# A change to a kernel

A Trainium2 kernel in raw Bass. Each change is traced through the code before it is run; then its result is given, and at the end why.

## The inputs

From the reference program:

~~~python
D_MODEL = 1024
BATCH = 1
SEQ = 1024
DEPTH = 1
N_META = 16
RWKV_HEADS = 8
HEAD_SIZE = 64
RWKV_WIDTH = RWKV_HEADS * HEAD_SIZE
CONV_GROUPS = 8
CONV_WIDTH = D_MODEL // 2
CONV_K = 3
DECAY_LORA = 64
AAA_LORA = 64
GATE_LORA = 128
N_EXPERTS = 32
TOP_K = 4
D_FF = D_MODEL
SWIGLU_ALPHA = 1.702
SWIGLU_LIMIT = 7.0
MOE_BLOCK = 128
NORM_EPS = 1e-5
LNX_EPS = 64e-5
IN_COLS = 3 * RWKV_WIDTH + 3 * CONV_WIDTH + 2 * D_MODEL
kernel_name = "hybrid_rwkv7_shortconv_moe_block"
_drawn_inputs = setup_inputs
def setup_inputs(seed: int = 0) -> dict:
    key = jax.random.key(seed)
    ks = iter(jax.random.split(key, 48))
    f32 = jnp.float32
    R, C, D = RWKV_WIDTH, CONV_WIDTH, D_MODEL
    def nrm(shape, scale):
        return scale * jax.random.normal(next(ks), shape, f32)
    def uni(shape):
        return jax.random.uniform(next(ks), shape, f32, 0.2, 0.8)
    n = jnp.arange(R, dtype=f32) / (R - 1)
    w0_base = (-6.5 + 5.0 * n ** 0.85)[None, :]
    return {
        "x": nrm((BATCH, SEQ, D), 1.0),
        "meta_tokens": nrm((N_META, D), 1.0),
        "ln1_g": 1.0 + nrm((DEPTH, D), 0.01),
        "w_in": nrm((DEPTH, D, IN_COLS), D ** -0.5),
        "mu_r": uni((DEPTH, R)),
        "mu_k": uni((DEPTH, R)),
        "mu_v": uni((DEPTH, R)),
        "mu_w": uni((DEPTH, D)),
        "mu_a": uni((DEPTH, D)),
        "mu_g": uni((DEPTH, D)),
        "w0": w0_base + nrm((DEPTH, R), 0.1),
        "w_w1": nrm((DEPTH, D, DECAY_LORA), D ** -0.5),
        "w_w2": nrm((DEPTH, DECAY_LORA, R), 0.1 * DECAY_LORA ** -0.5),
        "a0": nrm((DEPTH, R), 0.1),
        "w_a1": nrm((DEPTH, D, AAA_LORA), D ** -0.5),
        "w_a2": nrm((DEPTH, AAA_LORA, R), AAA_LORA ** -0.5),
        "w_g1": nrm((DEPTH, D, GATE_LORA), D ** -0.5),
        "w_g2": nrm((DEPTH, GATE_LORA, R), GATE_LORA ** -0.5),
        "k_k": 0.85 + nrm((DEPTH, R), 0.05),
        "k_a": 1.0 + nrm((DEPTH, R), 0.05),
        "r_k": nrm((DEPTH, R), 0.1),
        "lnx_g": 1.0 + nrm((DEPTH, R), 0.01),
        "lnx_b": nrm((DEPTH, R), 0.01),
        "w_o_rwkv": nrm((DEPTH, R, D), R ** -0.5),
        "conv_w": nrm((DEPTH, CONV_K, C), CONV_K ** -0.5),
        "w_o_conv": nrm((DEPTH, C, D), C ** -0.5),
        "w_o": nrm((DEPTH, D, D), D ** -0.5),
        "ln2_g": 1.0 + nrm((DEPTH, D), 0.01),
        "w_router": nrm((DEPTH, D, N_EXPERTS), D ** -0.5),
        "b_router": nrm((DEPTH, N_EXPERTS), 0.01),
        "w_e_gate": nrm((DEPTH, N_EXPERTS, D, D_FF), D ** -0.5),
        "b_e_gate": nrm((DEPTH, N_EXPERTS, D_FF), 0.01),
        "w_e_up": nrm((DEPTH, N_EXPERTS, D, D_FF), D ** -0.5),
        "b_e_up": nrm((DEPTH, N_EXPERTS, D_FF), 0.01),
        "w_e_down": nrm((DEPTH, N_EXPERTS, D_FF, D), D_FF ** -0.5),
        "b_e_down": nrm((DEPTH, N_EXPERTS, D), 0.01),
        "lnf_g": 1.0 + nrm((D,), 0.01),
    }
def setup_inputs(seed=0):
    import zlib
    import numpy as np
    out = dict(_drawn_inputs(seed))
    spreads = {}
    factors = {'mu_w': 8.0,
     'w_w1': 6.143,
     'w_w2': 4.264,
     'lnx_g': 13.944,
     'lnx_b': 13.353,
     'b_e_gate': 23.103,
     'b_e_up': 29.151,
     'b_e_down': 53.166,
     'lnf_g': 154.469,
     'ln2_g': 3.18,
     'b_router': 2.936}
    for name, (base, spread) in spreads.items():
        noise = np.random.default_rng([zlib.crc32(name.encode()), seed]).standard_normal(out[name].shape)
        drawn = base * np.exp(spread * noise) if base else spread * noise
        out[name] = jnp.asarray(drawn.astype(out[name].dtype))
    for name, factor in factors.items():
        out[name] = (out[name] * factor).astype(out[name].dtype)
    return out
~~~

## The kernel

This version passes the check below. Parts that the changes do not touch are left out, as marked.

~~~python
from contextlib import ExitStack
import concourse.bass as bass
from concourse import mybir
class Plan:
    def __init__(self, nc, at):
        self.nc, self.at = nc, at
    def __call__(self, name, shape, dt=mybir.dt.float32):
        size = 4
        for n in shape[1:]:
            size *= n
        t = self.nc.alloc_sbuf_tensor_at(name, shape, dt, offset=self.at)
        self.at += (size + 31) // 32 * 32
        return t[(slice(None),) * len(shape)]
def mixing_program(nc, ctx, a, bank, keep, shared):
# ... lines 15 to 22 left out
    TOK = 1040
    NT = 10
    TP = TOK // NT
    KT = D // 128
    RW = 512
    NJ = RW // 128
    HS = 64
    NCH = 4
    CH = TOK // NCH
# ... lines 32 to 34 left out
    L = 52
    LP = 64
    NC = TOK // L
# ... lines 38 to 45 left out
    def sem(name):
        return ctx.enter_context(nc.semaphore(name))
    ident, eps_t, h_all, zero_out, wo_add = shared['ident'], shared['eps_t'], shared['h_all'], shared['zero_out'], shared['wo_add']
    epsx_t = keep("epsx_t", [128, 1])
    dz = keep("dz", [128, 8])
    ones_t = keep("ones_t", [128, 1])
    START = shared['start']
    wk = Plan(nc, START)
    AT = wk("AT", [128, NU, 4, L])
    ATf = AT.rearrange("p u m t -> p u (m t)")
    mxt = wk("mxt", [128, NC, HS])
    np_ = wk("np_", [128, NC, HS])
    S = wk("S", [128, NC, HS])
    wk.at = max(wk.at, START + 33280)
    Tw = wk("Tw", [128, NU, LP])
    U = Plan(nc, START + 33280)("U", [128, NU, HS])
    wk.at += 4 * NU * LP
    Rw = wk("Rw", [128, NU, LP])
    Tm, Rm = Tw[:, :, 0:L], Rw[:, :, 0:L]
    wk.at += 4 * NU * LP
    P1 = wk("P1", [128, 2, UB, LP])
    wk.at += 3328 - 4 * 2 * UB * LP
    Vt = wk("Vt", [128, NP, 128])
    Bt = wk("Bt", [128, NP, 128])
    Kt = wk("Kt", [128, NP, 128])
# ... lines 71 to 76 stand in the diff
    pb = pr("pb", [128, 3, TOK + 2])
    r_t = pr("r_t", [128, TOK])
    k_t = pr("k_t", [128, TOK])
# ... lines 80 to 85 left out
    kk = pr("kk", [128, TOK])
    tmp = pr("tmp", [128, TOK])
    nrm = pr("nrm", [128, TOK])
# ... lines 89 to 118 left out
    xnT = com("xnT", [128, KT, TOK])
    yg = com("yg", [128, NJ, TOK])
    ring_at = com.at
    ring = com("ring", [128, 3, KT, 128])
    bones = com("bones", [128, 128])
# ... lines 124 to 133 left out
    lg = com("lg", [128, TOK])
# ... lines 135 to 137 left out
    wg2j = com("wg2j", [128, 128])
    v_t = com("v_t", [128, NC, LP])
    rkb = com("rkb", [128, TOK])
    y_t = com("y_t", [128, TOK])
    ar = com("ar", [128, 2, NC, LP])
# ... lines 143 to 166 left out
    shared.update(mT=mT, wo_hi=wo_hi, wo_raw=wo_raw, wo_lo=wo_lo, m_hi=m_hi, m_lo=m_lo, WO_EARLY=WO_EARLY,
                  after_hi=wk.at + 4 * KT * D, after_wo=wo.at, rt_end=early_at)
# ... lines 169 to 174 left out
    assert at == 84
    JV = {name: i for i, name in enumerate(('mu_r', 'mu_k', 'mu_v', 'w0', 'a0', 'k_k', 'k_a', 'r_k', 'lnx_g', 'lnx_b'))}
    def pj(name):
# ... lines 178 to 185 stand in the diff
    for i in range(len(STEPS) + 1):
        if i < len(STEPS):
            PE_J.append(('P',) + STEPS[i])
        if 1 <= i <= len(STEPS):
            PE_J.append(('D',) + STEPS[i - 1])
        if i in XA_AFTER:
            PE_J.append(('xa', XA_AFTER.index(i)))
# ... lines 193 to 203 stand in the diff
    DVE_J = (['k_d', 'k', 'kkr'] + [('cs', c) for c in range(NC)]
             + ['csx', 'km', 'kmod', 'nmax', 'nrec', 'kk', 'at', 'ba', 'bh', 'kh', 'pc', 'r_d', 'r', 'rkb', 'rt', 'v_d', 'v']
             + [x for u in range(NP) for x in [('A', u)] + ([('T', 0, (u - 7) // 2)] if u in (7, 9) else [])])
    for i in range(len(STEPS) + 1):
# ... lines 208 to 211 left out
        if i >= 1:
            DVE_J.append(('R',) + STEPS[i - 1])
            if STEPS[i - 1][0] < LEVELS - 1:
# ... lines 215 to 222 stand in the diff
        def __init__(self, sem, labels):
            self.sem, self.labels, self.next = sem, {x: i for i, x in enumerate(labels)}, 0
            assert len(self.labels) == len(labels)
        def done(self, eng, label, j, passed=None):
            eng.wait_ge(self.sem, j * len(self.labels) + self.labels[label] + 1)
            if passed is not None:
                eng.sem_inc(passed, 1)
        def mark(self, ins, label):
            assert self.labels[label] == self.next, label
            self.next = (self.next + 1) % len(self.labels)
            ins.then_inc(self.sem, 1)
    pe_j = Order(sem("pe_j"), PE_J)
    act_j = Order(sem("act_j"), ACT_J)
    dve_j = Order(sem("dve_j"), DVE_J)
# ... lines 237 to 242 left out
    ring_in = [sem(f"ring_in{s}") for s in range(3)]
# ... lines 244 to 266 left out
    pe_passed = sem("pe_passed")
# ... lines 268 to 270 left out
    ring_hi_done = sem("ring_hi_done")
    ring_lo_done = sem("ring_lo_done")
# ... lines 273 to 278 stand in the diff
        return w[:, bass.ds(c0, n)].rearrange("(k p) c -> p k c", p=128)
    def x_tile(t):
# ... lines 281 to 283 left out
    def on_sync(sp):
# ... lines 285 to 291 left out
        def load(i, c0):
            sp.dma_start(ring[:, i, :, :], cols(w_in, c0)).then_inc(ring_in[i], 16)
# ... lines 294 to 302 left out
        with sp.Fori(0, NJ - 1) as j:
            sp.wait_ge(k_ps, j * NCH + NCH)
            sp.sem_inc(sp_passed, 1)
# ... lines 306 to 309 left out
        sp.wait_ge(k_ps, NJ * NCH)
# ... lines 311 to 314 left out
        with sp.Fori(0, NJ - 1) as j:
            for i in range(3):
                sp.wait_ge(conv_ps, j * 12 + 4 * i + 4)
                sp.sem_inc(sp_passed, 1)
# ... lines 319 to 333 left out
        with sp.Fori(0, KT // 2 - 1) as dd:
            for s, (into, arrived) in enumerate(((ring, ring_in), (ring2, ring2_in))):
                sp.wait_ge(gate_ps, dd * 8 + 4 * s + 4)
                sp.sem_inc(sp_passed, 1)
# ... lines 338 to 345 left out
    def on_gpsimd(pool):
# ... lines 347 to 385 left out
        for c in range(NCH):
            pool.wait_ge(xnT_done, 2 * min(NT, -(-CH * (c + 1) // TP)))
# ... lines 388 to 390 left out
            if first:
                nc.gpsimd.tensor_scalar(dx[:, 0, :, 0:1], xnT[:, :, 0:1], -1.0, None, ALU.mult).then_inc(dx_done, 1)
            nc.gpsimd.tensor_tensor(dx[:, c % 2, :, first:], xnT[:, :, CH * c + first - 1:CH * (c + 1) - 1],
                                    xnT[:, :, CH * c + first:CH * (c + 1)], ALU.subtract).then_inc(dx_done, 1)
# ... lines 395 to 402 left out
        with pool.Fori(0, NJ) as j:
            pool.wait_ge(col_free, j + 1)
            pool.sem_inc(pool_passed, 1)
# ... lines 406 to 418 left out
                                                    ALU.add), ('R0', b))
            pe_j.done(pool, ('g', NCH - 1), j, pool_passed)
# ... lines 421 to 426 stand in the diff
        for t in range(NT):
            act.wait_ge(x_got[t], 16 * len(x_tile(t)))
# ... lines 429 to 433 left out
            nc.scalar.activation(rstd[:, t:t + 1], ss[:, t:t + 1], ACT.Sqrt, bias=eps_t[0:TP, :], scale=1.0 / D
                                 ).then_inc(std0_done, 1)
# ... lines 436 to 441 stand in the diff
            nc.scalar.activation(lw[0:64, t], bank[c % 2][0:64, 0:CH], ACT.Tanh).then_inc(lora_done, 1)
# ... lines 443 to 455 stand in the diff
                pe_j.done(act, ('z', c), j)
                act_j.mark(nc.scalar.activation(sg[:, CH * c:CH * (c + 1)], bank[c % 2][:, 0:CH], ACT.Sigmoid,
                                                bias=pj('w0')), ('z', c))
                act_j.mark(nc.scalar.activation(a_t[:, CH * c:CH * (c + 1)], bank[6 + c % 2][:, 0:CH], ACT.Sigmoid,
# ... lines 460 to 476 stand in the diff
            q = 0
            for x in TA:
                for g, (g0, g1) in enumerate(evac_groups()):
# ... lines 480 to 487 left out
                    act_j.mark(nc.scalar.activation(dst, src, ACT.Copy), ('t', x, g))
                    q += 1
            for g, (g0, g1) in enumerate(((0, 8), (8, 16), (16, 20))):
# ... lines 491 to 496 stand in the diff
                    act_j.mark(nc.scalar.activation(by_pair(x1t, g, e)[:, :, 0:L], bank[4 - 2 * g + e][:, 0:5 * L].rearrange(
                        "p (c n) -> p c n", n=L), ACT.Copy), ('xc', g, e))
            for g in range(5):
# ... lines 500 to 505 stand in the diff
                    act_j.mark(nc.scalar.activation(by_pair(y_t.rearrange("p (c t) -> p c t", t=L), g, e),
                                                    bank[Y_BANK[g][e]][:, 0:5 * L].rearrange("p (c t) -> p c t", t=L), ACT.Copy),
                               ('y', g, e))
# ... lines 509 to 518 stand in the diff
        def weights_hi(i, arrived):
            act.wait_ge(ring_in[i], arrived)
            nc.scalar.activation(ring_hi[:, i, :, :], ring[:, i, :, :], ACT.Copy).then_inc(ring_hi_done, 1)
        def weights2_hi(i, arrived):
            act.wait_ge(ring2_in[i], arrived)
            nc.scalar.activation(ring2_hi[i][:, :, :], ring2[:, i, :, :], ACT.Copy).then_inc(ring2_hi_done, 1)
# ... lines 525 to 542 left out
        def gate_steps(dd, last):
            for s in range(2):
                for c in range(NCH):
# ... lines 546 to 548 left out
                    for m in range(2):
                        nc.scalar.activation(gt[:, b, m, :], bank[4 * b + m][:, 0:256], ACT.Sigmoid).then_inc(gate_sig, 1)
# ... lines 551 to 558 left out
    def on_vector(dve):
        def xnT_copy(t):
            dve.wait_ge(xnT_ps, t + 1)
            for h in range(2):
                nc.vector.tensor_tensor(xnT[:, 4 * h:4 * h + 4, TP * t:TP * (t + 1)],
                                        bank[2 * (t % 2) + h][:, 0:4 * TP].rearrange("p (k t) -> p k t", k=4),
                                        vec[:, VEC['ln1_g'] + 4 * h:VEC['ln1_g'] + 4 * h + 4].unsqueeze(2).to_broadcast(
                                            [128, 4, TP]), ALU.mult).then_inc(xnT_done, 1)
        nc.vector.memset(eps_t[:, :], EPS).then_inc(dve_c, 1)
# ... lines 568 to 573 stand in the diff
        for t in range(NT):
            dve.wait_ge(std0_done, t + 1)
            nc.vector.reciprocal(rstd[:, t:t + 1], rstd[:, t:t + 1]).then_inc(rstd0_done, 1)
# ... lines 577 to 598 left out
        def tt(label, out, a_, b_, op):
            dve_j.mark(nc.vector.tensor_tensor(out, a_, b_, op), label)
        def stt(label, out, in0, s, in1, op0, op1):
            dve_j.mark(nc.vector.scalar_tensor_tensor(out=out, in0=in0, scalar=s, in1=in1, op0=op0, op1=op1), label)
        def chunks(x):
            return x.rearrange("p (c t) -> p c t", t=L)
        with dve.Fori(0, NJ) as j:
            nc.vector.memset(pb[:, :, 0:2], 0.0).then_inc(pbz, 1)
# ... lines 607 to 614 stand in the diff
                dve_j.done(dve, x + '_d', j)
                stt(x, dst, dst, pj('mu_' + x), new, ALU.mult, ALU.add)
            pool_j.done(dve, 'vj', j)
            shift_mix('k', k_t[:, :])
            dve_j.done(dve, 'k', j)
            dve_j.mark(nc.vector.tensor_scalar(kk[:, :], k_t[:, :], pj('k_k'), None, ALU.mult), 'kkr')
            for c in range(NC):
                act_j.done(dve, ('z', min(NCH - 1, (L * (c + 1) - 1) // CH)), j)
# ... lines 623 to 695 left out
            dve_j.mark(nc.vector.tensor_copy(S[:, 1, :], np_[:, 0, :]), ('S', 0))
# ... lines 697 to 700 left out
            for g in range(2):
                pe_j.done(dve, ('u', g), j)
                for h in range(2):
                    tt(('u', g, h), U.rearrange("p (c h) n -> p c h n", h=2)[:, 5 * g:5 * g + 5, h, :],
# ... lines 705 to 716 stand in the diff
            tt('yn', y_t[:, :], y_t[:, :], nrm[:, :], ALU.mult)
            dve_j.done(dve, 'yn', j)
            dve_j.mark(nc.vector.tensor_scalar(y_t[:, :], y_t[:, :], pj('lnx_g'), pj('lnx_b'), ALU.mult, ALU.add), 'yaff')
            dve_j.done(dve, 'yaff', j)
            tt('ysum', y_t[:, :], y_t[:, :], kk[:, :], ALU.add)
            dve_j.done(dve, 'ysum', j)
            for c in range(NCH):
                pe_j.done(dve, ('g', c), j)
                tt(('yg', c), yg[:, bass.ds(j, 1), CH * c:CH * (c + 1)].rearrange("p a t -> p (a t)"),
                   bank[(0, 1, 6, 7)[c]][:, 0:CH], y_t[:, CH * c:CH * (c + 1)], ALU.mult)
            nc.vector.memset(dz[:, 0:1], 0.0).then_inc(col_free, 1)
# ... lines 728 to 740 left out
        dve.wait_ge(k_ps, NCH * (NJ + 1))
# ... lines 742 to 746 left out
        nc.vector.memset(dz[:, 1:2], 0.0).then_inc(conv_step, 6)
# ... lines 748 to 765 left out
        nc.vector.memset(dz[:, 2:3], 0.0).then_inc(gate_mul, 6)
# ... lines 767 to 785 left out
    def on_tensor(pe):
# ... lines 787 to 798 left out
        def mm(ps, lhsT, rhs, start=True, stop=True):
            return nc.tensor.matmul(ps, lhsT, rhs, start=start, stop=stop)
        def hp(h):
            return slice(HS * h, HS * (h + 1))
        def ep(e):
# ... lines 804 to 816 stand in the diff
            if c >= 2:
                pe.wait_ge(lora_done, 3 * (c - 1))
            pe.wait_ge(mix_done, 2 * c + 1)
            for k in range(KT):
                mm(bank[b][0:64, 0:CH], lraw[:, k, 0:64], xmix[:, b, 0, k, :], k == 0, k == KT - 1)
                ins = mm(bank[b][64:128, 0:CH], lraw[:, k, 64:128], xmix[:, b, 1, k, :], k == 0, k == KT - 1)
            ins.then_inc(lora_ps, 1)
            pe.wait_ge(mix_done, 2 * c + 2)
            for k in range(KT):
# ... lines 826 to 831 stand in the diff
            for c in range(NCH):
                if c >= 2:
# ... lines 834 to 854 stand in the diff
                if x in 'kv':
                    dve_j.done(pe, 'kh' if x == 'k' else 'v', j)
                for g, (g0, g1) in enumerate(evac_groups()):
                    if q >= 2:
                        act_j.done(pe, ('t', TA[(q - 2) // 3], (q - 2) % 3), j)
                    for c in range(g0, g1):
                        src = dict(v=v_t, b=bh, k=kh)[x][:, 2 * c:2 * c + 2, :] if x != 'a' else ar[:, 0, 2 * c:2 * c + 2, :]
# ... lines 862 to 889 left out
            for i in range(len(STEPS) + 1):
                if i < len(STEPS):
                    l, b = STEPS[i]
                    dve_j.done(pe, ('T', l - 1, b), j, pe_passed)
                    if i >= 2:
                        dve_j.done(pe, ('P',) + STEPS[i - 2], j, pe_passed)
                    for m in range(UB):
                        for e in range(2):
                            ins = mm(bank[2 + i % 2][ef(e), L * m:L * (m + 1)], ATf[ep(e), UB * b + m, 0:LP], Tm[ep(e), UB * b + m, :])
                    pe_j.mark(ins, ('P', l, b))
                if 1 <= i <= len(STEPS):
                    l, b = STEPS[i - 1]
                    dve_j.done(pe, ('P', l, b), j, pe_passed)
                    for m in range(UB):
                        for e in range(2):
                            ins = mm(bank[4 + (i - 1) % 2][ef(e), L * m:L * (m + 1)], P1[ep(e), (i - 1) % 2, m, :], Rm[ep(e), UB * b + m, :])
# ... lines 906 to 911 stand in the diff
                for q in range(5 * g, 5 * g + 5):
                    for h in range(2):
                        for e in range(2):
                            ins = mm(bank[4 - 2 * g + e][hp(h), L * (q - 5 * g):L * (q - 5 * g + 1)], X[ep(e), 2 * q + h, 0:HS],
                                     Rm[ep(e), 2 * q + h, :])
                pe_j.mark(ins, ('xc', g))
            for g in range(5):
                if g >= 2:
                    act_j.done(pe, ('xb', g - 2), j, pe_passed)
                for m in range(4):
                    u = 4 * g + m
                    for e in range(2):
                        ins = mm(bank[6 + g % 2][ef(e), 128 * m:128 * (m + 1)], Rw[ep(e), u, :], X[ep(e), u, :])
                pe_j.mark(ins, ('xb', g))
            act_j.done(pe, ('xb', 4), j, pe_passed)
            for g in range(2):
                for q in range(5 * g, 5 * g + 5):
                    for h in range(2):
                        for e in range(2):
                            ins = mm(bank[2 + 2 * g + e][hp(h), HS * (q % 5):HS * (q % 5 + 1)], X[ep(e), 2 * q + h, 0:HS], Bt[ep(e), q, hp(h)])
# ... lines 932 to 941 left out
            def y_at(c, h):
                q, e = c // 2, c % 2
                return bank[Y_BANK[q // 5][e]][hp(h), L * (q % 5):L * (q % 5 + 1)]
            for c in range(NC):
                q, e = c // 2, c % 2
                for h in range(2):
                    mm(y_at(c, h), Vt[ep(e), q, hp(h)], AT[ep(e), 2 * q + h, 3, :], q % 5 == 0, False)
            for c in range(1, NC - 1):
                dve_j.done(pe, ('S', c - 1), j, pe_passed)
# ... lines 951 to 959 stand in the diff
                        for h in range(2):
                            ins = mm(bank[2 + 2 * g + h][ef(e), HS * (q % 5):HS * (q % 5 + 1)], x1t[hp(h), 2 * q + e, :], S[hp(h), 2 * q + e, :])
                pe_j.mark(ins, ('u', g))
            for c in range(NC):
                for h in range(2):
                    ins = mm(y_at(c, h), S[hp(h), c, :], ar[hp(h), 1, c, 0:L], False, False)
            pe_j.mark(ins, 'yS')
            pe_j.done(pe, 'yS', j, pe_passed)
            dve_j.done(pe, ('u', 1, 1), j, pe_passed)
            for g in range(2):
                for q in range(5 * g, 5 * g + 5):
                    for h in range(2):
                        for e in range(2):
# ... lines 973 to 999 stand in the diff
            mm(ps, w_hi, xm_lo[:, t[0], t[1]], False, False)
            return mm(ps, w_lo, xm_hi[:, t[0], t[1]], False, stop)
# ... lines 1002 to 1015 left out
        def gate_steps(dd):
            for s in range(2):
                if s == 0:
                    pe.wait_ge(ring_in[2], dd * 32 + 32 + 32 * NJ)
# ... lines 1020 to 1043 left out
def experts_program(nc, ctx, a, bank, shared, out):
# ... lines 1045 to 1051 left out
    TOK = 1024
    NT = 8
    TP = TOK // NT
    KT = D // 128
    E = 32
# ... lines 1057 to 1071 left out
    ident, eps_t, h_all, zero_out, wo_add = shared['ident'], shared['eps_t'], shared['h_all'], shared['zero_out'], shared['wo_add']
# ... lines 1073 to 1076 left out
    def sem(name):
        return ctx.enter_context(nc.semaphore(name))
# ... lines 1079 to 1111 left out
    lg = rt("lg", [TP, 2, E])
# ... lines 1113 to 1119 left out
    before = rt("before", [TP, NT + 1, E])
# ... lines 1121 to 1244 left out
    pe_passed = sem("pe_passed_e")
# ... lines 1246 to 1271 left out
    def on_sync(sp):
# ... lines 1273 to 1291 left out
        def load(e_reg, n, j, wide):
# ... lines 1293 to 1296 left out
            sp.sem_inc(sp_passed, 1)
# ... lines 1298 to 1316 left out
        sp.sem_inc(sp_passed, 1)
        sp.wait_ge(y_out[1], n_wide * 32 + 32)
        sp.sem_inc(sp_passed, 1)
# ... lines 1320 to 1327 left out
        for s in range(NRAW):
            sp.wait_ge(raw_in[s], rounds * (16 * NPIECE // NRAW) + 16)
            sp.sem_inc(sp_passed, 1)
    def on_gpsimd(pool):
# ... lines 1332 to 1383 left out
        def gather(r, wide):
# ... lines 1385 to 1390 left out
            pool.sem_inc(pool_passed, 1)
# ... lines 1392 to 1396 left out
            if wide:
                pool.wait_ge(idx_in[1], r * 64 + 64)
                pool.sem_inc(pool_passed, 1)
# ... lines 1400 to 1426 left out
        for first, last, wide in ((0, n_wide, True), (n_wide, rounds, False)):
            with pool.Fori(first, last) as r:
                pool.wait_ge(y_out[0], r * 16 + 16)
                pool.wait_ge(y_out[1], r * 32 + 32 if wide else n_wide * 32 + 32)
                pool.sem_inc(pool_passed, 1)
                nc.gpsimd.tensor_copy(slot_t, mid_t).then_inc(slot_kept, 1)
                if wide:
# ... lines 1434 to 1436 left out
                    pool.sem_inc(pool_passed, 1)
# ... lines 1438 to 1444 left out
                pool.sem_inc(pool_passed, 1)
# ... lines 1446 to 1451 left out
                pool.sem_inc(pool_passed, 1)
                if wide:
                    pool.wait_ge(ov_used, r * NPIECE + 10)
                    pool.sem_inc(pool_passed, 1)
# ... lines 1456 to 1458 left out
                else:
# ... lines 1460 to 1462 left out
                    pool.sem_inc(pool_passed, 1)
                    get_biases(r + 1, False)
                pool.wait_ge(y_read[0], r * 2 + 4)
                pool.sem_inc(pool_passed, 1)
                nc.gpsimd.indirect_dma_start(out=h_d, out_offset=bass.IndirectOffsetOnAxis(ap=slot_t[:, 0:1], axis=0),
                                             in_=y_rows, in_offset=None, compute_op=ALU.add).then_inc(y_out[0], 16)
                if wide:
                    pool.wait_ge(y_read[1], r * 2 + 4)
                    pool.sem_inc(pool_passed, 1)
# ... lines 1472 to 1476 left out
        pool.sem_inc(pool_passed, 1)
    def on_scalar(act):
        def gate_exp(u):
            act.wait_ge(gexp_in, u + 1)
            nc.scalar.activation(gates[:, u, :], gates[:, u, :], ACT.Exp).then_inc(gexp_done, 1)
        def split_m_hi(t):
            if t >= 2:
                act.wait_ge(wo_ps, 2 * (t - 1))
            nc.scalar.activation(m_hi[:, t % 2, :, :], mT[:, :, TP * t:TP * (t + 1)], ACT.Copy).then_inc(wo_m_hi_done, 1)
        def split_wo_hi(q):
# ... lines 1487 to 1492 left out
            nc.scalar.activation(wo_hi[:, q // KT, q % KT, :], wo_raw(q), ACT.Copy).then_inc(wo_m_hi_done, 1)
# ... lines 1494 to 1500 left out
        for t in range(NT + 1):
            if t == 3:
                act.wait_ge(bias_in, 48)
                nc.scalar.activation(bias_hi, bias_rows, ACT.Copy).then_inc(bias_hi_done, 1)
                act.wait_ge(pool_const, 9)
                nc.scalar.activation(kind_row, kind_f, ACT.Copy).then_inc(kind_done, 1)
                nc.scalar.activation(kind_ov, kind_f[:, :, 0:OV], ACT.Copy).then_inc(kind_done, 1)
            if t >= 1:
# ... lines 1509 to 1512 left out
                for h in range(2):
                    nc.scalar.activation(hnT[:, u % 2, 4 * h:4 * h + 4, :],
                                         bank[4 + h][:, 0:4 * TP].rearrange("p (k t) -> p k t", k=4),
                                         ACT.Copy).then_inc(hnT_done, 1)
# ... lines 1517 to 1535 left out
        def split_hi(n, use, j):
            act.wait_ge(raw_in[j % NRAW], use)
            act.wait_ge(piece_used, n + 1)
            nc.scalar.activation(w_hi[:, j % NRING, :, :], raw_piece(j), ACT.Copy).then_inc(hi_done, 1)
        def x_hi_part(r, f, wide):
            act.wait_ge(xT_ps[f], r + 1)
            if f < 2:
                tx = x_bank(f, wide)[:, :].rearrange("p (k s) -> p k s", k=4)
                nc.scalar.activation(x_hi[:, 4 * f:4 * f + 4, :], tx, ACT.Copy).then_inc(xhi_done[f], 1)
            else:
                nc.scalar.activation(x_ov, tx_ps[:, 0:KT * OV].rearrange("p (k s) -> p k s", k=KT), ACT.Copy).then_inc(xov_done, 1)
        def a_hi_part(r, h):
            act.wait_ge(aT_ps[0], r * 2 + h + 2)
            nc.scalar.activation(a_hi[:, 4 * h:4 * h + 4, :], ta_ps[:, :].rearrange("p (k s) -> p k s", k=4),
                                 ACT.Copy).then_inc(ahi_done, 1)
        def a_ov_part(r, h):
            act.wait_ge(aT_ps[1], r * 2 + h + 2)
            nc.scalar.activation(a_ov[:, 4 * h:4 * h + 4, :], ta_ps[:, 0:128].rearrange("p (c s) -> p c s", c=4),
                                 ACT.Copy).then_inc(aov_done, 1)
# ... lines 1555 to 1619 left out
    def on_vector(dve):
# ... lines 1621 to 1630 left out
        def choose(u):
            dve.wait_ge(logit_ps, u + 1)
            nc.vector.tensor_tensor(lg[:, u % 2, :], bank[6 + u % 2][0:TP, 0:E], br_b, ALU.add).then_inc(lg_read, 1)
# ... lines 1634 to 1818 left out
    def on_tensor(pe):
        def project_out(t, n):
            if n == 0:
                pe.wait_ge(wo_m_lo_done, WO_SPLITS['m', t])
            if t >= 2:
                pe.wait_ge(wo_add, 2 * (t - 2) + n + 1)
            ps = bank[2 * (t % 2) + n][0:TP, :]
            for k in range(KT):
                if t == 0:
                    pe.wait_ge(wo_m_lo_done, WO_SPLITS['w', KT * n + k])
                nc.tensor.matmul(ps, m_hi[:, t % 2, k, :], wo_hi[:, n, k, :], start=k == 0, stop=False)
                nc.tensor.matmul(ps, m_hi[:, t % 2, k, :], wo_lo(KT * n + k), start=False, stop=False)
                ins = nc.tensor.matmul(ps, m_lo[:, t % 2, k, :], wo_hi[:, n, k, :], start=False, stop=k == KT - 1)
            ins.then_inc(wo_ps, 1)
# ... lines 1833 to 1939 left out
        for first, last, wide in ((0, n_wide, True), (n_wide, rounds, False)):
# ... lines 1941 to 2003 left out
            if wide:
# ... lines 2005 to 2007 left out
                pe.sem_inc(pe_passed, 1)
    return on_sync, on_gpsimd, on_scalar, on_vector, on_tensor
def program(nc, a, out):
    f32 = mybir.dt.float32
    u32 = mybir.dt.uint32
    TOK, D, E, TOPK, ROWS = 1024, 1024, 32, 4, 128
    TP, NT = 128, 8
    MAXR = (TOK * TOPK + E * (ROWS - 1)) // ROWS + 2
    with ExitStack() as ctx:
        bank = [ctx.enter_context(nc.psum_tensor(f"bank{i}", [128, 512], f32)) for i in range(8)]
# ... lines 2018 to 2028 left out
        shared['zero_out'] = ctx.enter_context(nc.semaphore("zero_out"))
        for name in ("wo_add", "gate_mul"):
            shared[name] = ctx.enter_context(nc.semaphore(name))
        shared["h_in"] = [ctx.enter_context(nc.semaphore(f"h_in{n}")) for n in range(NT // 2)]
        shared["wo_in"] = [ctx.enter_context(nc.semaphore(f"wo_in{n}")) for n in range(3)]
        empty_rows = [hn_d[TOK:TOK + ROWS, :]]
        shared.update(hn_d=hn_d, h_d=h_d, slot_d=slot_d, slots=slots, bias_d=bias_d, rounds=MAXR, empty_rows=empty_rows,
                      zeroed=16 * len(empty_rows))
# ... lines 2037 to 2086 left out
~~~

## The check

Each version is built for the chip and then run in the instruction-level simulator with its race detector on. The run must end, and the outputs must be finite and agree with the reference within bounds. A version can fail by a data race, a semaphore race, a deadlock, NaN or inf, wrong values, a read of memory that it has not written, or a refusal by the build. The simulator fills memory that was never written with NaN and refuses most reads of bytes that still belong to an earlier tile.

## Change 1, to the kernel above

~~~diff
--- before.py
+++ after.py
@@ -71,6 +71,7 @@
     X = wk("X", [128, NU, 128])
     full_at = wk.at
     x1t = wk("x1t", [128, NC, LP])
+    pbk = wk("pbk", [128, TOK + 2])
     wk.at = START + 94784
     full = Plan(nc, full_at)("patterns", [128, LEVELS + 2, 128])
     pr = Plan(nc, START)
@@ -178,8 +179,8 @@
         return vj[:, JV[name]:JV[name] + 1]
     TA = 'bkav'
     Y_BANK = ((0, 1), (6, 7))
-    PE_J = ([('z', c) for c in range(NCH)] + [('p', 'r', 0), ('p', 'r', 1)] + [('n', c) for c in range(NCH)]
-            + [('p', 'r', 2), ('p', 'r', 3)] + [('p', 'v', c) for c in range(NCH)] + [('t', x, g) for x in TA for g in range(3)]
+    PE_J = ([('z', c) for c in range(NCH)] + [('p', 'r', 3)] + [('n', c) for c in range(NCH)]
+            + [('p', 'v', c) for c in range(NCH)] + [('t', x, g) for x in TA for g in range(3)]
             + [('A', g) for g in range(NP)])
     STEPS = [(l, b) for l in range(1, LEVELS) for b in range(NB)]
     XA_AFTER = (1, 3, 4)
@@ -193,11 +194,10 @@
     PE_J += ([('xc', g) for g in range(2)] + [('xb', g) for g in range(5)]
              + [('m', g) for g in range(2)] + [('nn', g) for g in range(2)] + [('s', c) for c in range(1, NC - 1)]
              + [('u', g) for g in range(2)] + ['yS'] + [('y', g) for g in range(2)]
-             + [('bs', c) for c in range(NCH)] + [('g', c) for c in range(NCH)]
-             + [('mean', c) for c in range(NCH)] + [('var', c) for c in range(NCH)])
-    ACT_J = ([('p', 'k', c) for c in range(NCH)] + [(x, c) for c in range(NCH) for x in 'za'] + ['sq', 'E1', 'E2', 'E0', ('p', 'r', 0), ('p', 'r', 1)]
-             + [('n', c) for c in range(NCH)] + [('p', 'r', 2), ('p', 'r', 3), ('p', 'v', 0), ('p', 'v', 1)]
-             + [('p', 'v', 2), ('p', 'v', 3)] + [('t', x, g) for x in TA for g in range(3)]
+             + [('mean', c) for c in range(NCH)] + [('bs', c) for c in range(NCH)]
+             + [('var', c) for c in range(NCH)] + [('g', c) for c in range(NCH)])
+    ACT_J = ([(x, c) for c in range(NCH) for x in 'za'] + ['sq'] + [('n', c) for c in range(NCH)] + ['E1', 'E2', 'E0', ('p', 'r', 3)]
+             + [('p', 'v', c) for c in range(NCH)] + [('t', x, g) for x in TA for g in range(3)]
              + [('xa', g) for g in range(3)]
              + [('xc', g, e) for g in range(2) for e in range(2)] + [('xb', g) for g in range(5)]
              + [('y', g, e) for g in range(2) for e in range(2)] + [('ysq', c) for c in range(NCH)] + [('var', c) for c in range(NCH)])
@@ -215,8 +215,8 @@
                 DVE_J.append(('T',) + STEPS[i - 1])
     DVE_J += ([('m', g, e) for g in range(2) for e in range(2)] + [('nn', g, e) for g in range(2) for e in range(2)]
               + ['S0'] + [('S', c) for c in range(NC - 1)]
-              + [('u', g, h) for g in range(2) for h in range(2)] + [('bo', c) for c in range(NCH)]
-              + [('yc', c) for c in range(NCH)] + ['yrec', 'yn', 'yaff', 'ysum'] + [('yg', c) for c in range(NCH)])
+              + [('u', g, h) for g in range(2) for h in range(2)] + [('yc', c) for c in range(NCH)]
+              + [('bo', c) for c in range(NCH)] + ['yrec', 'yn', 'yaff', 'ysum'] + [('yg', c) for c in range(NCH)])
     POOL_J = ['w2', 'wg2', 'vj', 'pads', 'cols'] + [(x, b) for b in range(NB) for x in ('M0', 'R0')]
     A_OF = [2 * (((UB * (b + 1) - 1) // 2) // 2) + 1 for b in range(NB)]
     class Order:
@@ -273,6 +273,9 @@
     ring2_hi_done = sem("ring2_hi_done")
     ring2_lo_done = sem("ring2_lo_done")
     k_ps = sem("k_ps")
+    k_ev = sem("k_ev")
+    r_ps = sem("r_ps")
+    r_ev = sem("r_ev")
     pbz = sem("pbz")
     w_in = a['w_in']
     def cols(w, c0, n=128):
@@ -421,6 +424,8 @@
             own_columns(bass.ds(j * 128 + 128, 128))
     def evac_groups():
         return ((0, 4), (4, 8), (8, 10))
+    R_AHEAD = 3
+    K_BANK = (6, 7, 3, 5)
     def by_pair(x, g, e):
         return x[:, 10 * g:10 * (g + 1), :].rearrange("p (q e) n -> p q e n", e=2)[:, :, e, :]
     def on_scalar(act):
@@ -436,6 +441,15 @@
             if t == 1:
                 act.wait_ge(vec_ps, 1)
                 nc.scalar.activation(vec[:, :], bank[7][:, 0:84], ACT.Copy).then_inc(vec_done, 1)
+        def keys_out(c, bk):
+            nc.scalar.activation(pbk[:, 2 + CH * c:2 + CH * (c + 1)], bank[bk][:, 0:CH], ACT.Copy).then_inc(k_ev, 1)
+        def receptance_out(c):
+            nc.scalar.activation(pb[:, 0, 2 + CH * c:2 + CH * (c + 1)], bank[4 + c % 2][:, 0:CH], ACT.Copy).then_inc(r_ev, 1)
+        def load_table(func, n):
+            nc.scalar.activation(dz[:, n:n + 1], eps_t[:, :], func)
+        for c in range(NCH):
+            act.wait_ge(k_ps, c + 1)
+            keys_out(c, 2 + c)
         for c in range(NCH):
             t = slice(CH * c, CH * (c + 1))
             act.wait_ge(lora_ps, 2 * c + 1)
@@ -443,13 +457,14 @@
             nc.scalar.activation(lw[64:128, t], bank[c % 2][64:128, 0:CH], ACT.Copy).then_inc(lora_done, 1)
             act.wait_ge(lora_ps, 2 * c + 2)
             nc.scalar.activation(lg[:, t], bank[6 + c % 2][:, 0:CH], ACT.Sigmoid).then_inc(lora_done, 1)
+        for c in range(R_AHEAD):
+            act.wait_ge(r_ps, c + 1)
+            receptance_out(c)
         with act.Fori(0, NJ) as j:
             def project_out(x, c, bk):
                 act_j.mark(nc.scalar.activation(pb[:, 'rkv'.index(x), 2 + CH * c:2 + CH * (c + 1)], bank[bk][:, 0:CH], ACT.Copy),
                            ('p', x, c))
-            for c in range(NCH):
-                act.wait_ge(k_ps, j * NCH + c + 1)
-                project_out('k', c, 2 + c)
+            load_table(ACT.Sigmoid, 4)
             act.wait_ge(col_free, j + 1)
             pool_j.done(act, 'vj', j)
             for c in range(NCH):
@@ -460,17 +475,17 @@
                                                 bias=pj('a0')), ('a', c))
             dve_j.done(act, 'kkr', j)
             act_j.mark(nc.scalar.activation(nrm[:, :], kk[:, :], ACT.Square), 'sq')
+            load_table(ACT.Sqrt, 5)
+            pe_j.done(act, ('n', NCH - 1), j)
+            for b in range(NCH):
+                act_j.mark(nc.scalar.activation(nrm[:, CH * b:CH * (b + 1)], bank[4 + b][:, 0:CH], ACT.Sqrt), ('n', b))
+            load_table(ACT.Exp, 6)
             dve_j.done(act, 'csx', j)
             act_j.mark(nc.scalar.activation(e1[:, :], cs[:, :], ACT.Exp, scale=-DECAY), 'E1')
             act_j.mark(nc.scalar.activation(e2[:, :], cs[:, :], ACT.Exp, scale=DECAY), 'E2')
             act_j.mark(nc.scalar.activation(e0[:, :], tmp[:, :], ACT.Exp, scale=-DECAY), 'E0')
-            for c in range(NCH):
-                if c == 2:
-                    pe_j.done(act, ('n', NCH - 1), j)
-                    for b in range(NCH):
-                        act_j.mark(nc.scalar.activation(nrm[:, CH * b:CH * (b + 1)], bank[4 + b][:, 0:CH], ACT.Sqrt), ('n', b))
-                pe_j.done(act, ('p', 'r', c), j)
-                project_out('r', c, c % 2)
+            pe_j.done(act, ('p', 'r', 3), j)
+            project_out('r', 3, 1)
             for c in range(NCH):
                 pe_j.done(act, ('p', 'v', c), j)
                 project_out('v', c, c % 2)
@@ -491,6 +506,10 @@
                 pe_j.done(act, ('xa', g), j)
                 act_j.mark(nc.scalar.activation(X[:, g0:g1, HS:128], bank[g % 2][:, 0:HS * (g1 - g0)].rearrange(
                     "p (u n) -> p u n", n=HS), ACT.Copy), ('xa', g))
+            dve_j.done(act, 'k', j)
+            for c in range(2):
+                act.wait_ge(k_ps, j * NCH + NCH + c + 1)
+                keys_out(c, K_BANK[c])
             for g in range(2):
                 pe_j.done(act, ('xc', g), j)
                 for e in range(2):
@@ -500,6 +519,9 @@
                 pe_j.done(act, ('xb', g), j)
                 act_j.mark(nc.scalar.activation(X[:, 4 * g:4 * g + 4, :], bank[6 + g % 2][:, :].rearrange(
                     "p (u n) -> p u n", n=128), ACT.Copy), ('xb', g))
+            for c in range(2, NCH):
+                act.wait_ge(k_ps, j * NCH + NCH + c + 1)
+                keys_out(c, K_BANK[c])
             for g in range(2):
                 pe_j.done(act, ('y', g), j)
                 for e in range(2):
@@ -509,10 +531,14 @@
             for c in range(NCH):
                 dve_j.done(act, ('yc', c), j)
                 act_j.mark(nc.scalar.activation(tmp[:, CH * c:CH * (c + 1)], y_t[:, CH * c:CH * (c + 1)], ACT.Square), ('ysq', c))
+            load_table(ACT.Sqrt, 7)
             for c in range(NCH):
                 pe_j.done(act, ('var', c), j)
-                act_j.mark(nc.scalar.activation(nrm[:, CH * c:CH * (c + 1)], bank[4 + c % 2][:, 0:CH], ACT.Sqrt,
+                act_j.mark(nc.scalar.activation(nrm[:, CH * c:CH * (c + 1)], bank[2 + c % 2][:, 0:CH], ACT.Sqrt,
                                                 bias=epsx_t[:, :], scale=1.0 / HS), ('var', c))
+            for c in range(R_AHEAD):
+                act.wait_ge(r_ps, j * R_AHEAD + R_AHEAD + c + 1)
+                receptance_out(c)
         def tokens_hi(c):
             nc.scalar.activation(xm_hi[:, :, EDGE[c]:EDGE[c + 1]], xnT[:, :, EDGE[c]:EDGE[c + 1]], ACT.Copy
                                  ).then_inc(xm_hi_done, 1)
@@ -568,6 +594,7 @@
         nc.vector.memset(zero, 0.0).then_inc(dve_c, 1)
         nc.vector.memset(epsx_t[:, :], LNX_EPS).then_inc(dve_c, 1)
         nc.vector.memset(pc[:, 3:4], 0.0).then_inc(dve_c, 1)
+        nc.vector.memset(pbk[:, 0:2], 0.0)
         nc.vector.memset(ones_t[:, :], 1.0).then_inc(dve_c, 1)
         nc.vector.memset(pc[:, 1:2], 0.0).then_inc(col_free, 1)
         nc.vector.memset(pc[:, 2:3], 0.0).then_inc(dve_c, 1)
@@ -607,8 +634,12 @@
             dve.wait_ge(pbz, j + 1)
             def shift_mix(x, dst):
                 i = 'rkv'.index(x)
-                act_j.done(dve, ('p', x, NCH - 1), j)
-                old, new = pb[:, i, 1:TOK + 1], pb[:, i, 2:TOK + 2]
+                if x == 'k':
+                    dve.wait_ge(k_ev, j * NCH + NCH)
+                    old, new = pbk[:, 1:TOK + 1], pbk[:, 2:TOK + 2]
+                else:
+                    act_j.done(dve, ('p', x, NCH - 1), j)
+                    old, new = pb[:, i, 1:TOK + 1], pb[:, i, 2:TOK + 2]
                 if x == 'v':
                     old, new = chunks(old), chunks(new)
                 tt(x + '_d', dst, old, new, ALU.subtract)
@@ -705,12 +736,13 @@
                        bank[2 + 2 * g + h][:, 0:5 * HS].rearrange("p (c n) -> p c n", n=HS),
                        X.rearrange("p (c h) n -> p c h n", h=2)[:, 5 * g:5 * g + 5, h, HS:128], ALU.add)
             for c in range(NCH):
-                pe_j.done(dve, ('bs', c), j)
-                tt(('bo', c), chunks(kk[:, CH * c:CH * (c + 1)]), chunks(bank[2 + c][:, 0:CH]), v_t[:, 5 * c:5 * c + 5, 0:L], ALU.mult)
-            for c in range(NCH):
                 pe_j.done(dve, ('mean', c), j)
                 stt(('yc', c), y_t[:, CH * c:CH * (c + 1)], bank[2 + c][:, 0:CH], -1.0 / HS, y_t[:, CH * c:CH * (c + 1)],
                     ALU.mult, ALU.add)
+            for c in range(NCH):
+                pe_j.done(dve, ('bs', c), j)
+                tt(('bo', c), chunks(kk[:, CH * c:CH * (c + 1)]), chunks(bank[(0, 1, 6, 7)[c]][:, 0:CH]), v_t[:, 5 * c:5 * c + 5, 0:L],
+                   ALU.mult)
             act_j.done(dve, ('var', NCH - 1), j)
             dve_j.mark(nc.vector.reciprocal(nrm[:, :], nrm[:, :]), 'yrec')
             dve_j.done(dve, 'yrec', j)
@@ -804,13 +836,18 @@
             return slice(LP * e, LP * e + L)
         def ef(e):
             return slice(LP * e, LP * (e + 1))
-        def project_keys(c):
+        def keys_part(c, k, bk):
+            ins = mm(bank[bk][:, 0:CH], ring[:, 1, k, :], xnT[:, k, CH * c:CH * (c + 1)], k == 0, k == KT - 1)
+            if k == KT - 1:
+                ins.then_inc(k_ps, 1)
+        def project_receptance(c):
             for k in range(KT):
-                ins = mm(bank[2 + c][:, 0:CH], ring[:, 1, k, :], xnT[:, k, CH * c:CH * (c + 1)], k == 0, k == KT - 1)
-            ins.then_inc(k_ps, 1)
+                ins = mm(bank[4 + c % 2][:, 0:CH], ring[:, 0, k, :], xnT[:, k, CH * c:CH * (c + 1)], k == 0, k == KT - 1)
+            ins.then_inc(r_ps, 1)
         pe.wait_ge(ring_in[1], 16)
         for c in range(NCH):
-            project_keys(c)
+            for k in range(KT):
+                keys_part(c, k, 2 + c)
         pe.wait_ge(lora_in, 48)
         for c in range(NCH):
             b = c % 2
@@ -826,6 +863,12 @@
                 ins = mm(bank[6 + b][:, 0:CH], lraw[:, k, 128:256], xmix[:, b, 2, k, :], k == 0, k == KT - 1)
             ins.then_inc(lora_ps, 1)
         pe.wait_ge(lora_done, 3 * NCH)
+        pe.wait_ge(ring_in[0], 16)
+        pe.wait_ge(k_ev, NCH)
+        for c in range(R_AHEAD):
+            if c >= 2:
+                pe.wait_ge(r_ev, c - 1)
+            project_receptance(c)
         with pe.Fori(0, NJ) as j:
             pool_j.done(pe, 'wg2', j)
             pe.wait_ge(col_free, j + 1)
@@ -834,21 +877,22 @@
                     act_j.done(pe, ('a', c - 2), j)
                 mm(bank[c % 2][:, 0:CH], w2j[0:64, :], lw[0:64, CH * c:CH * (c + 1)])
                 pe_j.mark(mm(bank[6 + c % 2][:, 0:CH], w2j[64:128, :], lw[64:128, CH * c:CH * (c + 1)]), ('z', c))
-            for q in range(2 * NCH):
-                x, c = 'rv'[q // NCH], q % NCH
-                if c == 0:
-                    pe.wait_ge(ring_in['rkv'.index(x)], j * 16 + 16)
-                if q < 2:
-                    act_j.done(pe, ('z', 2 + c), j)
-                else:
-                    act_j.done(pe, ('p', 'rv'[(q - 2) // NCH], (q - 2) % NCH), j)
+            act_j.done(pe, ('z', 3), j)
+            for k in range(KT):
+                ins = mm(bank[1][:, 0:CH], ring[:, 0, k, :], xnT[:, k, CH * 3:CH * 4], k == 0, k == KT - 1)
+            pe_j.mark(ins, ('p', 'r', 3))
+            act_j.done(pe, 'sq', j)
+            for b in range(NCH):
+                pe_j.mark(mm(bank[4 + b][:, 0:CH], bones[:, :], nrm[:, CH * b:CH * (b + 1)]), ('n', b))
+            pe.wait_ge(ring_in[2], j * 16 + 16)
+            for c in range(NCH):
+                if c == 1:
+                    act_j.done(pe, ('p', 'r', 3), j)
+                if c >= 2:
+                    act_j.done(pe, ('p', 'v', c - 2), j)
                 for k in range(KT):
-                    ins = mm(bank[c % 2][:, 0:CH], ring[:, 'rkv'.index(x), k, :], xnT[:, k, CH * c:CH * (c + 1)], k == 0, k == KT - 1)
-                pe_j.mark(ins, ('p', x, c))
-                if q == 1:
-                    act_j.done(pe, 'sq', j)
-                    for b in range(NCH):
-                        pe_j.mark(mm(bank[4 + b][:, 0:CH], bones[:, :], nrm[:, CH * b:CH * (b + 1)]), ('n', b))
+                    ins = mm(bank[c % 2][:, 0:CH], ring[:, 2, k, :], xnT[:, k, CH * c:CH * (c + 1)], k == 0, k == KT - 1)
+                pe_j.mark(ins, ('p', 'v', c))
             dve_j.done(pe, 'bh', j)
             q = 0
             for x in TA:
@@ -906,6 +950,10 @@
                     pe_j.mark(ins, ('D', l, b))
                 if i in XA_AFTER:
                     state_products(XA_AFTER.index(i))
+                if i == 0:
+                    pe.wait_ge(ring_in[1], j * 16 + 32)
+                if i < 2 * KT:
+                    keys_part(i // KT, i % KT, K_BANK[i // KT])
             act_j.done(pe, ('xa', 2), j, pe_passed)
             dve_j.done(pe, ('R', LEVELS - 1, NB - 1), j, pe_passed)
             for g in range(2):
@@ -951,9 +999,11 @@
                 for h in range(2):
                     ins = mm(bank[4][hp(h), 128 + HS * (c % 2):128 + HS * (c % 2 + 1)], mxt[hp(h), c, :], S[hp(h), c, :])
                 pe_j.mark(ins, ('s', c))
-                for h in range(2):
-                    mm(bank[2 + h][hp(h), 0:2 * L], mxt[hp(h), c, :], ar[hp(h), :, c, 0:L])
+                if c <= 2 * KT:
+                    keys_part(2 + (c - 1) // KT, (c - 1) % KT, K_BANK[2 + (c - 1) // KT])
             dve_j.done(pe, ('S', NC - 2), j, pe_passed)
+            pe.wait_ge(k_ev, j * NCH + 2 * NCH)
+            pe.sem_inc(pe_passed, 1)
             for g in range(2):
                 for q in range(5 * g, 5 * g + 5):
                     for e in range(2):
@@ -973,27 +1023,23 @@
                             ins = mm(y_at(2 * q + e, h), U[ep(e), 2 * q + h, :], AT[ep(e), 2 * q + h, 1, :], False, q == 5 * g + 4)
                 pe_j.mark(ins, ('y', g))
             for c in range(NCH):
-                pe_j.mark(mm(bank[2 + c][:, 0:CH], bones[:, :], rkb[:, CH * c:CH * (c + 1)]), ('bs', c))
-            act_j.done(pe, ('y', 1, 1), j)
+                act_j.done(pe, ('y', c // 2, 1), j)
+                pe_j.mark(mm(bank[2 + c][:, 0:CH], bones[:, :], y_t[:, CH * c:CH * (c + 1)]), ('mean', c))
             for c in range(NCH):
-                pe_j.mark(mm(bank[(0, 1, 6, 7)[c]][:, 0:CH], wg2j[:, :], lg[:, CH * c:CH * (c + 1)]), ('g', c))
+                pe_j.mark(mm(bank[(0, 1, 6, 7)[c]][:, 0:CH], bones[:, :], rkb[:, CH * c:CH * (c + 1)]), ('bs', c))
+            for c in range(NCH):
+                act_j.done(pe, ('ysq', c), j)
+                if c >= 2:
+                    act_j.done(pe, ('var', c - 2), j)
+                pe_j.mark(mm(bank[2 + c % 2][:, 0:CH], bones[:, :], tmp[:, CH * c:CH * (c + 1)]), ('var', c))
             for c in range(NCH):
                 dve_j.done(pe, ('bo', c), j)
-                pe_j.mark(mm(bank[2 + c][:, 0:CH], bones[:, :], y_t[:, CH * c:CH * (c + 1)]), ('mean', c))
-            pe.wait_ge(ring_in[1], j * 16 + 32)
-            dve_j.done(pe, ('yc', 0), j)
-            project_keys(0)
-            for c in range(NCH):
-                act_j.done(pe, ('ysq', c), j)
-                if c == 0:
-                    dve_j.done(pe, ('yc', NCH - 1), j)
+                pe_j.mark(mm(bank[(0, 1, 6, 7)[c]][:, 0:CH], wg2j[:, :], lg[:, CH * c:CH * (c + 1)]), ('g', c))
+            pe.wait_ge(ring_in[0], j * 16 + 32)
+            for c in range(R_AHEAD):
                 if c >= 2:
-                    act_j.done(pe, ('var', c - 2), j)
-                pe_j.mark(mm(bank[4 + c % 2][:, 0:CH], bones[:, :], tmp[:, CH * c:CH * (c + 1)]), ('var', c))
-            project_keys(1)
-            for c in (2, 3):
-                act_j.done(pe, ('var', c), j)
-                project_keys(c)
+                    pe.wait_ge(r_ev, j * R_AHEAD + R_AHEAD + c - 1)
+                project_receptance(c)
         pe.wait_ge(col_free, NJ + 1)
         def three(ps, w_hi, w_lo, t, start, stop):
             mm(ps, w_hi, xm_hi[:, t[0], t[1]], start, False)
~~~

### Trace

1. Hunks in order.
- `pbk` is added to `wk` after `x1t`.
- `PE_J`, `ACT_J` and `DVE_J` lose the `('p','k')` labels and `('p','r',0..2)`. The mean, bs, var and g labels move.
- New semaphores are `k_ev`, `r_ps` and `r_ev`. New constants are `R_AHEAD = 3` and `K_BANK = (6, 7, 3, 5)`.
- ScalarE gains `keys_out`, `receptance_out` and `load_table` (dz columns 4 to 7). Its prelude evacuates the keys before the lora work and three receptance chunks after it. In the loop, key chunks 0 and 1 leave before the xc copies and chunks 2 and 3 after the xb copies. Receptance chunks 0 to 2 leave at the end.
- VectorE gains a memset of `pbk[:, 0:2]`, reads k from `pbk`, and swaps yc with bo.
- TensorE spreads key matmuls over the STEPS loop (banks 6, 7) and the s loop (banks 3, 5). Receptance goes to banks 4 and 5, and mean/bs/var/g are re-banked.

2. Space for `pbk`. Byte offsets from START: AT 16640, three 5120 tensors to 32000, raised to 33280. Tw with its padding reaches 43520 and Rw with its padding 53760. P1 and its padding give 57088, Vt/Bt/Kt 72448, and X 82688 = `full_at` (with NU 20, NP 10). `x1t` ends at 87808 and `pbk` at 92000, below 94784. "patterns" at `full_at` has LEVELS + 2 rows of 512 bytes; with LEVELS = 6 that is 4096, so it ends before `pbk`. Whether an early-phase tensor lies under `pbk` is decided in lines left out.

3. Who writes the `pbk` pad? `nc.vector.memset(pbk[:, 0:2], 0.0)` has no increment of its own. Later memsets on the same FIFO queue do increment, including `col_free`. The later read `k_d` follows waits on `k_ev` and on pool's 'vj'. The bytes are written under that name before the read. Whether 'vj' follows `col_free` is not printed.

4. Counts of `k_ps` and `k_ev`. The prelude gives 4 of each, and each j adds 4. ScalarE in iteration j waits `j * NCH + NCH + c + 1`: 5 to 8 for j = 0, 17 to 20 for j = 3. VectorE waits `k_ev` at `j * NCH + NCH`: 4 for j = 0. TensorE waits `j * NCH + 2 * NCH` before u: 8 for j = 0. All are reachable, and one engine increments each.

5. Overwriting `pbk`: could `keys_out(0)` of iteration j overwrite chunk j before VectorE has read it? ScalarE first does `dve_j.done(act, 'k', j)`, and 'k' is the last reader of `pbk`. Closed.

6. Key chunk 0 in bank 6. On TensorE, `if i < 2 * KT: keys_part(i // KT, i % KT, K_BANK[i // KT])` gives bank 6 for i = 0..7 and bank 7 for i = 8..15. `k_ps` rises after i = 7 and again after i = 15. ScalarE then reads: `act.wait_ge(k_ps, ...)`, `keys_out(c, K_BANK[c])`, a Copy from bank 6 and then from bank 7, each incrementing only `k_ev`.

7. Who writes bank 6 next? After the STEPS loop TensorE does `act_j.done(pe, ('xa', 2), j, pe_passed)` and `dve_j.done(pe, ('R', LEVELS - 1, NB - 1), j, pe_passed)`. It runs the xc matmuls in banks 4, 5, 2, 3, then the xb loop. There, `if g >= 2: act_j.done(pe, ('xb', g - 2), j, pe_passed)` guards only g = 2, 3, 4. For g = 0 it writes `bank[6 + g % 2]`, bank 6, and for g = 1 bank 7. Does anything order these writes after `keys_out`?

8. Test each wait. ('xa', 2) is marked on ScalarE before `keys_out(0)`, so it says nothing about it. The R wait comes from VectorE. Could VectorE carry the order? It would need to have seen `k_ev`, or an act_j label after the keys copies. VectorE's printed `k_ev` wait of iteration j is for `j * NCH + NCH`, met by the previous group. The next act_j labels, ('xc', g, e), need pe_j ('xc', g), which TensorE issues only after the R wait. R therefore cannot depend on them without a cycle. TensorE's own `k_ev` wait stands after the s loop, later than xb.

9. So for j = 0 the ScalarE read of bank 6 (chunk 0) and the TensorE write of bank 6 (xb, g = 0) have no order between them. The same holds for bank 7 with chunk 1 and g = 1. The gap in issue is several steps for chunk 1 if there are about 20 steps, so timing often keeps them apart, but nothing enforces it. The Trainium skill's PSUM page says that a TensorE write and a ScalarE read on one bank and quadrant at once collide and that the hardware does not arbitrate, so a semaphore must guard the bank. Before the change, keys used banks 2 to 5 and were copied at the head of the loop, so xb needed no such wait for g = 0 and 1.

10. Key chunks 2 and 3 in banks 3 and 5. Chunk 2 starts at c = 1 after `('S', 0)`, which follows m and nn on VectorE. Chunk 3 starts at c = 9. `k_ev` is waited for before u reuses banks 3 and 5. Closed, and this is the guard that xb lacks.

11. Receptance. The prelude puts chunk 0 in bank 4, chunk 1 in bank 5, and chunk 2 in bank 4 after `r_ev` ≥ 1. In the loop, chunk 2 waits `j * 3 + 4`, which is 4 for j = 0. 'n' writes banks 4 to 7 after 'sq', which ScalarE issues after its receptance copies. `pb` row 0 overlays AT, but AT's last reads feed 'y', whose copies ScalarE has already made. Closed within the loop. What replaces that memory after the last trip is left out.

12. The tail. Mean 0 and 1 wait y(0,1), and mean 2 and 3 wait y(1,1). The bs products use banks 0, 1, 6, 7 after all y copies. Var 0 enters bank 2 after ysq 0, which follows yc 0; var 2 re-enters after ('var', 0) is read. The g products wait bo in the same bank. Closed. For deadlock: ScalarE reaches `keys_out(1)` with `k_ps` raised at i = 15, and nothing in the remaining steps needs ScalarE. No cycle is seen there.

13. Weighing. The unordered pair in steps 7 to 9 is present in every iteration, whatever the schedule, and a detector that works from ordering flags it in the first trip of `j`. No finite-value fault or hang was found ahead of it. The forecast is a data race on PSUM banks 6 and 7 between `keys_out` and the first two xb groups.

Verdict before the run: it fails with a data race (chance of passing: 13 in 100).

### Result

The version failed with a data race.

~~~text
PsumBankConflict: PSUM bank conflict (core 0): PE WRITE(bank6) and the earlier Activation READ(bank6) both use PSUM bank 6, partitions 0-31, and nothing orders them: the earlier instruction is Activation instruction #80 and engine PE is only synchronized with Activation instructions through #79.
Prior Instruction I-1795 : ACT Activation wait:S[k_ps]>=R[Activation_tmp_1792] out=[dt.float32@pbk_68_set+2:[[1042, 128], [1, 260]]] in=[dt.float32@bank6_set:[[512, 128], [1, 260]], 0, 1, 0] func=ActivationFunctionType.Copy  update:S[k_ev]++1
Current Instruction I-5710 :  PE Matmult out=[dt.float32@bank6_set:[[512, 64], [1, 128]]] in=[dt.float32@X_66_set:[[2560, 52], [1, 128]], dt.float32@Rw_61_set:[[1280, 52], [1, 64]]] start_tensor_calc=True stop_tensor_calc=True tile_size=(64, 64) tile_position=(0, 0) 
~~~

## Trying a fix

Steps 7 to 9 found this. I-1795 is `keys_out(0)` reading bank 6, Activation #80; I-5710 is the xb matmul for g = 0, with PE synchronized only through #79. Bank 7 repeats it. The last receptance copies also lack a wait before VectorE leaves the loop.

~~~diff
--- before.py
+++ after.py
@@ -772,4 +772,5 @@
                                     ).then_inc(ring2_lo_done, 1)
         dve.wait_ge(k_ps, NCH * (NJ + 1))
+        dve.wait_ge(r_ev, R_AHEAD * (NJ + 1))
         tokens_lo(0)
         weights_lo(0, 1)
@@ -967,4 +968,7 @@
                 if g >= 2:
                     act_j.done(pe, ('xb', g - 2), j, pe_passed)
+                else:
+                    pe.wait_ge(k_ev, j * NCH + NCH + g + 1)
+                    pe.sem_inc(pe_passed, 1)
                 for m in range(4):
                     u = 4 * g + m
~~~

For j = 0 the new waits are `k_ev` 5 and 6, exactly the copies out of banks 6 and 7. ScalarE makes them before the xc copies and needs nothing from xb, so no cycle arises. `r_ev` ends at 3 + 3 * 4 = 15, which the VectorE wait asks for. The first run stopped in the loop, so memory reuse in left-out lines, by GpSimd for instance, may still hide a second fault. Chance of passing: 77 in 100.

The patched version passed the check.

The patched run confirms the cure: the patched version passes, though it was not run on a chip. Each xb group, g = 0 and 1, waits only for its own key copy, and gives up only a start before that copy. The claim "also lack a wait before VectorE leaves the loop" guesses at left-out lines; the added `r_ev` wait stands after the loop. No run tested that hunk alone, so its need is not proven.

## Why change 1 failed

The deciding rule, from the Trainium skill's PSUM page, is that two engines on one bank and quadrant need a semaphore between them. Before the change the key copies stood ahead of ('xa', 2) on ScalarE, so the wait on that label covered them.

On a chip an overlap would raise `PSUM_COLLISION` and corrupt the read. Whether timing makes them overlap is not run, so harm is unclear.

The trace in hindsight. The forecast was right, by the real cause. Steps 6 to 8 decided it.

Step 1 is false in "`PE_J`, `ACT_J` and `DVE_J` lose the `('p','k')` labels and `('p','r',0..2)`". Only `ACT_J` loses `('p','k')`; `PE_J` and `ACT_J` lose `('p','r',0..2)`; `DVE_J` is only reordered. Step 1 is also false in "mean/bs/var/g are re-banked": the mean products stay in `bank[2 + c]` and the g products in banks 0, 1, 6 and 7, and only bs and var change banks. Its "Receptance goes to banks 4 and 5" holds for chunks 0 to 2 only; chunk 3 is still made inside the loop, in bank 1.

LEVELS = 6 in step 2 and "about 20 steps" in step 9 rest on left-out lines.

The first result settles the bank 6 pair; the bank 7 pair rests on the code. The doubt about what lies under `pbk` did not fail the check. For `pb` after the last trip the run says less, because the patched version also holds VectorE there until all receptance copies are made.

To carry over. When a matmul's result moves to another PSUM bank and its evacuation signals a new semaphore, check that the next writer of that bank is ordered after the evacuation, for example by a wait on that semaphore or on the increment of a later compute instruction of the evacuating engine, first loop trips included: a guard that starts at `g >= 2` protects nothing for g = 0 and 1.
